# A change to a kernel

A Trainium2 kernel in raw Bass. Each change is traced through the code before it is run; then its result is given, and at the end why.

## The inputs

From the reference program:

~~~python
D_MODEL = 1024
BATCH = 1
SEQ = 512
DEPTH = 2
D_MIX = 1024
DA_HEADS = 4
DA_HEAD_DIM = 64
DA_V_DIM = 2 * DA_HEAD_DIM
DA_QK = DA_HEADS * 2 * DA_HEAD_DIM
DA_WIDTH = DA_HEADS * DA_V_DIM
HG_HEADS = 4
HG_K_DIM = 128
HG_V_DIM = 128
HG_K = HG_HEADS * HG_K_DIM
HG_WIDTH = HG_HEADS * HG_V_DIM
IN_SIZES = (DA_QK, DA_QK, DA_WIDTH, HG_K, HG_K, HG_K, HG_WIDTH, HG_WIDTH)
D_IN = DA_QK * 2 + DA_WIDTH + HG_K * 3 + HG_WIDTH * 2
D_FF = 2816
CONV_WIDTH = 3
ROPE_THETA = 10000.0
Q_BLOCK = 128
CHUNK = 64
EPS = 1e-6
EXP_CLAMP = 30.0
kernel_name = "hybrid_diffattn_hgrn2_convglu_encoder"
_drawn_inputs = setup_inputs
def setup_inputs(seed: int = 0) -> dict:
    key = jax.random.key(seed)
    ks = jax.random.split(key, 24)
    f32 = jnp.float32
    nrm = lambda k, shape, scale: jax.random.normal(k, shape, f32) * scale
    gain = lambda k, shape: 1.0 + 0.02 * jax.random.normal(k, shape, f32)
    x = jax.random.normal(ks[0], (BATCH, SEQ, D_MODEL), f32)
    offsets = jax.random.randint(ks[1], (BATCH, 1), 0, 1024, dtype=jnp.int32)
    positions = (jnp.arange(SEQ, dtype=jnp.int32)[None, :] + offsets).astype(jnp.int32)
    return {
        "x": x,
        "positions": positions,
        "mix_norm_g": gain(ks[2], (DEPTH, D_MODEL)),
        "w_in": nrm(ks[3], (DEPTH, D_MODEL, D_IN), D_MODEL ** -0.5),
        "q_norm_g": gain(ks[4], (DEPTH, DA_HEAD_DIM)),
        "k_norm_g": gain(ks[5], (DEPTH, DA_HEAD_DIM)),
        "lam_q1": nrm(ks[6], (DEPTH, DA_HEAD_DIM), 0.1),
        "lam_k1": nrm(ks[7], (DEPTH, DA_HEAD_DIM), 0.1),
        "lam_q2": nrm(ks[8], (DEPTH, DA_HEAD_DIM), 0.1),
        "lam_k2": nrm(ks[9], (DEPTH, DA_HEAD_DIM), 0.1),
        "diff_out_g": gain(ks[10], (DEPTH, DA_V_DIM)),
        "hg_lb_logits": nrm(ks[11], (DEPTH, 2, HG_K), 0.5),
        "hg_out_g": gain(ks[12], (DEPTH, HG_V_DIM)),
        "w_out": nrm(ks[13], (DEPTH, D_MIX, D_MODEL), D_MIX ** -0.5),
        "ffn_norm_g": gain(ks[14], (DEPTH, D_MODEL)),
        "w_up": nrm(ks[15], (DEPTH, D_MODEL, 2 * D_FF), D_MODEL ** -0.5),
        "conv_w": nrm(ks[16], (DEPTH, CONV_WIDTH, 2 * D_FF), CONV_WIDTH ** -0.5),
        "conv_b": nrm(ks[17], (DEPTH, 2 * D_FF), 0.02),
        "w_down": nrm(ks[18], (DEPTH, D_FF, D_MODEL), D_FF ** -0.5),
    }
def setup_inputs(seed=0):
    import zlib
    import numpy as np
    out = dict(_drawn_inputs(seed))
    spreads = {}
    factors = {'q_norm_g': 4.876,
     'k_norm_g': 4.176,
     'lam_q2': 5.402,
     'diff_out_g': 3.582,
     'hg_out_g': 5.563,
     'ffn_norm_g': 2.987,
     'conv_b': 3.035}
    for name, (base, spread) in spreads.items():
        noise = np.random.default_rng([zlib.crc32(name.encode()), seed]).standard_normal(out[name].shape)
        drawn = base * np.exp(spread * noise) if base else spread * noise
        out[name] = __import__('jax').numpy.asarray(drawn.astype(out[name].dtype))
    for name, factor in factors.items():
        out[name] = (out[name] * factor).astype(out[name].dtype)
    return out
~~~

## The kernel

This version passes the check below. Parts that the changes do not touch are left out, as marked.

~~~python
from contextlib import ExitStack
import numpy as np
import concourse.bass as bass
from concourse import mybir
F32 = mybir.dt.float32
F32R = mybir.dt.float32r
I32 = mybir.dt.int32
U8 = mybir.dt.uint8
ALU = mybir.AluOpType
ACT = mybir.ActivationFunctionType
AX = mybir.AxisListType
P = 128
D = 1024
S = 512
DEPTH = 2
HEADS = 4
# ... lines 17 to 19 left out
KT = D // P
TT = S // P
FT = DFF // P
UNIT = KT * P
# ... lines 24 to 27 left out
UNITS = U_DOWN + N_DOWN
ROWS = FT - 4
U_TAIL = U_DOWN + ROWS
PARTS = {"dq": 0, "dk": 1, "dv": 2, "hq": 3, "zf": 4, "zb": 5, "hi": 6, "hg": 7}
ORDER = [("zf", 0), ("zf", 1), ("zb", 0), ("zb", 1), ("hq", 0), ("hq", 1),
         ("zf", 2), ("zf", 3), ("zb", 2), ("zb", 3), ("hi", 0), ("hi", 1),
         ("dk", 0), ("dq", 0), ("dv", 0), ("hq", 2), ("hq", 3),
         ("dk", 1), ("dq", 1), ("dv", 1), ("dk", 2), ("dq", 2), ("dv", 2), ("hi", 2),
         ("dk", 3), ("dq", 3), ("dv", 3), ("hi", 3), ("hg", 0), ("hg", 1), ("hg", 2), ("hg", 3)]
SLOTS = N_IN + N_OUT
AT = {unit: u for u, unit in enumerate(ORDER)}
GATES = [unit for unit in ORDER if unit[0] in ("zf", "zb")]
ROPES = [unit for unit in ORDER if unit[0] in ("dk", "dq")]
# ... lines 41 to 45 left out
FIRST_ITEM, FIRST_STEP = 7, 17
STATS = {13: ("dk", 0), 14: ("dq", 0), 18: ("dk", 1), 19: ("dq", 1), 20: ("hgo", 0), 21: ("dk", 2), 22: ("dq", 2),
         23: ("hgo", 1), 24: ("dao", 0), 25: ("dk", 3), 26: ("dq", 3), 27: ("dao", 1), 30: ("dao", 2),
# ... lines 49 to 56 stand in the diff
def step_of(s):
    a = s - FIRST_STEP
    return a if 0 <= a < STEPS else None
def tokens_of(s):
    return ORDER[s - 1] if 0 < s <= N_IN and ORDER[s - 1][0] in ("hi", "dv") else None
def bank6_uses():
    uses = []
# ... lines 64 to 75 stand in the diff
LEAD_HIGH = 6
C_IDENT = 0
C_MEAN_D = C_IDENT + P
C_MEAN_H = C_MEAN_D + P
C_FREQ = C_MEAN_H + P
C_LAM = C_FREQ + 1
C_OML = C_LAM + DEPTH
C_EPS = C_OML + DEPTH
C_LN8 = C_EPS + 1
NC = C_LN8 + 1
R_MIXG, R_FFNG, R_QG, R_KG, R_DAG, R_HGG = 0, 8, 16, 17, 18, 19
R_LAM = 20
R_QS, R_KS = 24, 25
R_CONV = 26
NR = R_CONV + 8 * (FT + 2)
class Signal:
    def __init__(self, sem, per):
        self.sem, self.per = sem, per
    def at(self, layer, n, step=None):
        at = layer * self.per + n
        return self.sem, at if step is None else step + at
class Chain:
    def __init__(self, eng, sem, base=0):
        self.eng, self.sem, self.base, self.n = eng, sem, base, 0
# ... lines 100 to 103 left out
def build(nc, xT, wts, cst, msk, par, lbl, pos, outT):
    ctx = ExitStack()
    mix = ExitStack()
    heads = ExitStack()
    ffn = ExitStack()
    def sb(name, shape, dt=F32, scope=ctx):
        return scope.enter_context(nc.sbuf_tensor(name, shape, dt))
    def sem(name):
        return ctx.enter_context(nc.semaphore(name))
    def signal(name, per):
        return Signal(sem(name), per)
    with ctx:
# ... lines 116 to 120 left out
        dag = sb("dag", [P, 1])
# ... lines 122 to 130 left out
        sq = sb("sq", [P, 2, S])
        rstd = sb("rstd", [P, 2, S])
        tmp = sb("tmp", [P, 2, S])
        cosT = sb("cosT", [P, S])
# ... lines 135 to 141 stand in the diff
        KTOK = sb("KTOK", [P, 2, 2, TT - 1, P], F32, mix)
        ST = sb("ST", [P, 2, 2, TT - 1, P], F32, mix)
        QQ = sb("QQ", [P, 2, HEADS * S], F32, mix)
        T = sb("T", [P, 2, HEADS * S], F32, mix)
        HI = sb("HI", [P, TT, S], F32, mix)
        V = sb("V", [P, TT, S], F32, mix)
        QO = sb("QO", [P, HEADS, S], F32, mix)
        K2 = sb("K2", [P, 2, S], F32, mix)
        E = sb("E", [P, 2, S], F32, mix)
        wT = sb("wT", [P, 2, TT, P], F32, mix)
# ... lines 152 to 156 left out
        yH = sb("yH", [P, KT, S], F32R, heads)
        yL = sb("yL", [P, KT, S], F32R, heads)
        heads.close()
# ... lines 160 to 166 left out
        ang, turns, big, wrap = (V[:, n, :] for n in range(4))
        posi = W[:].bitcast(I32)
        B6 = len(BANK6)
# ... lines 170 to 184 left out
        hL_ready = signal("hL_ready", 16)
        unit_ev = signal("unit_ev", N_IN)
        z_sig = signal("z_sig", 8)
        z_done = signal("z_done", 8)
        bank6_full = signal("bank6_full", B6)
# ... lines 190 to 198 stand in the diff
        tot_ready = signal("tot_ready", 14)
        lv_mm = signal("lv_mm", 32)
# ... lines 201 to 208 left out
        sc_mm = signal("sc_mm", STEPS)
        neg_max = signal("neg_max", STEPS)
# ... lines 211 to 217 stand in the diff
        yL_ready = signal("yL_ready", KT)
        wo_done = signal("wo_done", 3)
# ... lines 220 to 241 left out
        def cst_at(c, n=P):
            return C[:, c:c + n]
        def blocks(v, h):
            return v.rearrange("p (n two h) -> p n two h", two=2, h=h)
        def head(t, plane, hd, i=0, n=TT):
            return t[:, plane, hd * S + i * P:hd * S + (i + n) * P]
# ... lines 248 to 263 left out
        def crossing(t, hd, i, h, left, n=1):
# ... lines 265 to 269 left out
        def out_head(kind, hd):
            return head(QQ, 0, hd) if kind == "hgo" else QO[:, hd, :]
# ... lines 272 to 274 left out
        def low(dve, l, k, n, col):
            dve.wait_ge(*hH_ready.at(l, 8 * n + k + 1))
            dve.scalar_tensor_tensor(hL[:, k, :], x[:, k, :], R[:, col + k:col + k + 1], hH[:, k, :].bitcast(F32),
                                     ALU.mult, ALU.subtract).then_inc(hL_ready.sem, 1)
        def square_of(k):
            return rstd[:, 0, :] if k == 0 else (sq, tmp)[(k - 1) // 2 % 2][:, (k - 1) % 2, :]
        def add_square(eng, l, k, n):
# ... lines 282 to 284 left out
            eng.tensor_tensor(square_of(0), square_of(0), square_of(k), ALU.add).then_inc(sq_added.sem, 1)
        def load_params(sp_, row):
            sp_.dma_start(R[:], par[row].rearrange("a p n -> (a p) n")).then_inc(par_in.sem, 16)
        lraw, le, lp = sm[:, 0:2, :], sm[:, 2:4, :], sm[:, 4:6, :]
        lmax, lsum = sm[:, 6, :], sm[:, 7, :]
        with nc.Block() as block:
            @block.sync
            def _(sp_):
# ... lines 293 to 308 left out
                def swap(l, n):
                    kind, hd = ROPES[n]
                    tile = K2 if kind == "dk" else QO
                    at = hd % 2 if kind == "dk" else hd
                    sp_.wait_ge(*unit_ev.at(l, AT[ROPES[n]] + 1))
                    if n >= 2:
                        sp_.wait_ge(*scaled.at(l, JOB[ROPES[n - 2]] + 1))
# ... lines 316 to 395 left out
            def _(pe):
                for l in range(DEPTH):
# ... lines 398 to 401 left out
                    def mean(n):
                        pe.wait_ge(*sq_added.at(l, 7 * n + 7))
                        pe.matmul(bank[5][:], cst_at(C_MEAN_D), square_of(0), start=True, stop=True).then_inc(sq_mean.sem, 1)
                    def lambdas():
                        pe.wait_ge(*lam_set.at(l, 1))
                        pe.matmul(bank[3][:, 0:2], cst_at(C_MEAN_D), lamc[:, 0:2], start=True, stop=True)\
                          .then_inc(lam_sum.sem, 1)
                    def column(u, out, ks, fresh=None):
                        for k in ks:
                            if fresh is not None:
# ... lines 412 to 414 left out
                    def bank6(use):
                        if BANK6[use]:
                            pe.wait_ge(*bank6_free.at(l, BANK6[use]))
                    def to_tokens(unit):
                        pe.wait_ge(*unit_ev.at(l, AT[unit] + 1))
                        bank6(("tokens", unit))
                        for i in range(TT):
                            m = pe.transpose(bank[6][:, i * P:i * P + P], ev[:, i * P:i * P + P], cst_at(C_IDENT))
                        m.then_inc(bank6_full.sem, 1)
# ... lines 424 to 431 stand in the diff
                            to_keys(pair, lv - TURN_F)
                        if lv == CARRY:
# ... lines 434 to 439 left out
                        elif n == 0:
                            pe.wait_ge(*lam_exp.at(l, 1))
                        for r in range(2):
                            hd, b = 2 * pair + r, bank[2 + r]
# ... lines 444 to 446 left out
                            elif lv == 1:
# ... lines 448 to 450 left out
                            for i in range(TT):
                                o = b[:, i * P:i * P + P]
                                if lv == 0:
                                    m = pe.matmul(o, kx[:, r, i * P:i * P + P], head(QQ, 1, hd, i, 1),
# ... lines 455 to 461 left out
                    def to_keys(pair, d):
                        if d == 0:
                            pe.wait_ge(*hg_k.at(l, 7 * pair + 7))
                        for r in range(2):
# ... lines 466 to 469 left out
                            for n, i in enumerate(carried(d)):
                                m = pe.transpose(bank[2 + r][:, n * P:n * P + P], head(KK, d, 2 * pair + r, i, 1),
                                                 cst_at(C_IDENT))
                            m.then_inc(kt_mm.sem, 1)
                    def carry(pair, d):
                        if d == 0:
                            pe.wait_ge(*bank6_free.at(l, BANK6[("tokens", ("hi", 2 * pair + 1))] + 1))
                        for r in range(2):
# ... lines 478 to 482 left out
                            for n, i in enumerate(carried(d)):
                                m = pe.matmul(bank[2 + r][:, n * P:n * P + P], KTOK[:, r, d, n, :], HI[:, i, hd * P:hd * P + P],
                                              start=True, stop=True)
                            m.then_inc(kv_mm.sem, 1)
                    def gather(pair):
                        pe.wait_ge(*hg_q.at(l, 9 * pair + 9))
                        for r in range(2):
                            hd = 2 * pair + r
# ... lines 491 to 501 stand in the diff
                        if qt == 0:
                            pe.wait_ge(*scaled.at(l, JOB[("dq", hd)] + 1))
                        if a:
                            pe.wait_ge(*exps.at(l, a))
                        for c in range(2):
                            r = slice(HD * c, HD * c + HD)
                            m = pe.matmul(bank[4 + c][:], QO[r, hd, qt * P:qt * P + P], K2[r, hd % 2, :],
                                          start=True, stop=True)
                        m.then_inc(sc_mm.sem, 1)
                    def turn(a):
                        bank6(("turn", a))
                        pe.wait_ge(*w_ready.at(l, a + 1))
                        for k in range(TT):
                            m = pe.transpose(bank[6][:, k * P:k * P + P], W[:, k * P:k * P + P], cst_at(C_IDENT))
                        m.then_inc(bank6_full.sem, 1)
                    def values(a):
                        hd, qt = divmod(a, 4)
                        pe.wait_ge(*bank6_free.at(l, BANK6[("turn", a)] + 1))
# ... lines 520 to 526 stand in the diff
                        if half == 0:
                            if u == 0 and l:
                                pe.wait_ge(*x_upd.at(l - 1, KT + 5))
# ... lines 530 to 543 left out
                    def out_half(u, half):
# ... lines 545 to 547 left out
                        if j < 4:
                            p = 2 * j + half
                            pe.wait_ge(*yL_ready.at(l, p + 1))
                            for m_ in range(4):
                                if p == 0:
                                    if m_ == 0:
                                        pe.wait_ge(*oh_ready.at(l, HEADS))
                                    if m_ >= 2:
                                        pe.wait_ge(*unit_ev.at(l, N_IN - 3 + m_))
                                m = triple(bank[X_BANK[m_]][:], u % 2, half * S + m_ * P, yH[:, p, :], yL[:, p, :],
                                           p == 0, p == KT - 1)
                                if p == KT - 1 and m_ < 3:
                                    m.then_inc(wo_done.sem, 1)
                        else:
# ... lines 562 to 568 stand in the diff
                            m.then_inc(w_used.sem, 1)
                    if l == 0:
                        pe.wait_ge(cst_in, 16)
                    for s in range(SLOTS):
                        if item_of(s) is not None:
                            item(item_of(s))
                        if step_of(s) is not None:
                            scores(step_of(s))
                        if tokens_of(s) is not None:
# ... lines 578 to 593 stand in the diff
                            values(step_of(s - 1))
                    pe.wait_ge(*x_upd.at(l, 4))
                    def pair(i, q, first):
                        for c in range(2):
                            u = U_UP + 2 * q + c
                            b = bank[2 * q + c]
# ... lines 600 to 637 left out
            def _(act):
# ... lines 639 to 644 left out
                for l in range(DEPTH):
                    eps = cst_at(C_EPS, 1)
# ... lines 647 to 661 left out
                    def root(n):
                        act.wait_ge(*sq_mean.at(l, n + 1))
                        act.activation(rms[:], bank[5][:], ACT.Ln, bias=eps).then_inc(rms_ln.sem, 1)
                        act.wait_ge(*rms_ln.at(l, n + 1))
                        act.activation(rms[:], rms[:], ACT.Exp, scale=-0.5).then_inc(rms_ready.sem, 1)
                    def logs():
# ... lines 668 to 679 stand in the diff
                    def stat_square(job):
                        kind, hd = job
                        src = sq[:, JOB[job] % 2, :]
                        if kind in ("dk", "dq"):
                            act.wait_ge(*unit_ev.at(l, AT[job] + 1))
                            of = rope_tile(kind, hd)
                        elif job == ("dao", HEADS - 1):
                            act.wait_ge(*pv_mm.at(l, STEPS))
                            of = bank[7][:]
                        else:
# ... lines 690 to 695 stand in the diff
                        act.activation(k, z, ACT.Sigmoid, scale=-1.0)
                        act.activation(z, z, ACT.Sigmoid).then_inc(z_sig.sem, 1)
                    def tokens(unit):
                        kind, hd = unit
                        use = BANK6[("tokens", unit)]
                        act.wait_ge(*bank6_full.at(l, use + 1))
                        dst = HI if kind == "hi" else V
                        act.activation(dst[:, :, hd * P:(hd + 1) * P], bank[6][:].rearrange("p (i c) -> p i c", i=TT), ACT.Copy)\
                           .then_inc(bank6_free.sem, 1)
                    def item(n):
                        pair, lv = divmod(n, PAIR_ITEMS)
                        if lv == 0:
                            for r in range(2):
# ... lines 709 to 711 left out
                                act.activation(diag(r), bank[2 + r][:].rearrange("p (i t) -> p i t", i=TT), ACT.Copy)\
                                   .then_inc(a_cp.sem, 1)
                        if lv in (TURN_F, TURN_B):
                            d = lv - TURN_F
                            for r in range(2):
# ... lines 717 to 719 left out
                                act.activation(KTOK[:, r, d, :, :].rearrange("p n c -> p (n c)"), bank[2 + r][:, 0:3 * P], ACT.Copy)\
                                   .then_inc(kt_ready.sem, 1)
                        if lv <= 6:
# ... lines 723 to 726 left out
                            act.activation(kx[:].rearrange("p r t -> p (r t)").rearrange("p (n two h) -> p n two h", two=2, h=h),
                                           crossing(KK, 2 * pair, 0, h, 0, 2 * TT), ACT.Copy).then_inc(kx_ready.sem, 1)
                    def recurrent_out(pair):
                        for r in range(2):
                            act.wait_ge(*av_mm.at(l, 2 * pair + r + 1))
                            act.activation(head(QQ, 0, 2 * pair + r), bank[2 + r][:], ACT.Copy).then_inc(oh_ready.sem, 1)
                    def back(a):
                        use = BANK6[("turn", a)]
                        act.wait_ge(*bank6_full.at(l, use + 1))
                        if a >= 2:
                            act.wait_ge(*pv_mm.at(l, a - 1))
                        act.activation(wT[:, a % 2, :, :], bank[6][:].rearrange("p (k q) -> p k q", k=TT), ACT.Copy)\
                            .then_inc(bank6_free.sem, 1)
                    def exponentials(a):
# ... lines 741 to 743 left out
                        for c in range(2):
                            e = act.activation(E[:, c, :], bank[4 + c][:], ACT.Exp,
                                               bias=sm[:, a, c:c + 1], accum_out=sm[:, a, 2 + c:3 + c])
                        e.then_inc(exps.sem, 1)
                    def head_out(hd):
                        act.wait_ge(*pv_mm.at(l, 4 * hd + 4))
# ... lines 750 to 758 stand in the diff
                            act.wait_ge(*unit_ev.at(l, AT[("hg", hd)] + 1))
                            act.activation(gs(hd), gs(hd), ACT.Silu).then_inc(gs_done.sem, 1)
                        logs()
                    def norm_tile(k):
                        act.wait_ge(*x_upd.at(l, k + 1))
                        act.activation(hH[:, k, :], x[:, k, :], ACT.Identity,
                                       scale=R[:, R_FFNG + k:R_FFNG + k + 1]).then_inc(hH_ready.sem, 1)
                        square(l, 1, k)
                    if l == 0:
                        for k in range(KT):
                            act.wait_ge(x_in[k], 16)
                            input_high(act, k)
                        high_now(1)
# ... lines 772 to 777 stand in the diff
                            if l == 0:
                                for k in range(4, KT):
# ... lines 780 to 782 left out
                            if l == 0:
                                act.wait_ge(pre_dve, 2 * DEPTH)
                                act.activation(le, le, ACT.Exp).then_inc(pre_act, 1)
                            act.wait_ge(*lam_sum.at(l, 1))
# ... lines 787 to 800 stand in the diff
                            tokens(tokens_of(s))
                        if s == 12:
                            if l == 0:
                                act.wait_ge(angles, 1)
# ... lines 805 to 814 stand in the diff
                            back(step_of(s - 1))
                        if step_of(s) is not None:
                            exponentials(step_of(s))
                        if item_of(s) is not None and item_of(s) % PAIR_ITEMS == OUT:
# ... lines 819 to 831 left out
                    def pair(i, q, first):
                        for c, dst in enumerate((ua, uv)):
# ... lines 834 to 838 left out
                            act.activation(dst[:, q, :], uu[:, q, c, :], ACT.Identity, bias=cw[:, q, 4 * c + 3:4 * c + 4],
                                           scale=cw[:, q, 4 * c + 1:4 * c + 2]).then_inc(conv_init.sem, 1)
# ... lines 841 to 869 left out
            def _(dve):
# ... lines 871 to 877 left out
                def split(u):
                    dve.wait_ge(*w_high.at(0, u + 1))
                    dve.tensor_tensor(wL[:, u, :], raw[:, u, :], wH[:, u, :].bitcast(F32), ALU.subtract).then_inc(w_split.sem, 1)
# ... lines 881 to 895 left out
                for l in range(DEPTH):
                    dve.wait_ge(*par_in.at(l, 16))
                    lv4 = R[:, R_LAM:R_LAM + 4].rearrange("p (a b) -> p a b", b=2)
                    dve.tensor_tensor(lamc[:, 0:2], lv4[:, :, 0], lv4[:, :, 1], ALU.mult).then_inc(lam_set.sem, 1)
# ... lines 900 to 940 left out
                    def evict(u):
                        kind, hd = ORDER[u]
# ... lines 943 to 953 left out
                        elif kind == "hg":
# ... lines 955 to 959 left out
                        else:
                            dst = ev[:]
                            before = [v for v in range(u) if ORDER[v][0] in ("hi", "dv")]
                            if before:
                                dve.wait_ge(*bank6_full.at(l, BANK6[("tokens", ORDER[before[-1]])] + 1))
                        if u == 0:
                            dve.wait_ge(*rms_ready.at(l, 1))
                        dve.tensor_tensor(dst, unit_bank(u)[:], rms[:], ALU.mult).then_inc(unit_ev.sem, 1)
                    def rope(n):
                        kind, hd = ROPES[n]
                        j = JOB[ROPES[n]]
                        t, q, other = tmp[:, n % 2, :], rope_tile(kind, hd), swp[:, n % 2, :]
                        gain, gain_s = (R_QG, R_QS) if kind == "dq" else (R_KG, R_KS)
                        dve.wait_ge(*unit_ev.at(l, AT[ROPES[n]] + 1))
                        if n == 0 and l == 0:
                            dve.wait_ge(tables, 1)
                        ch(dve.scalar_tensor_tensor(t, q, R[:, gain:gain + 1], cosT[:], ALU.mult, ALU.mult))
                        dve.wait_ge(*swapped[n % 2].at(l, 64 * (n // 2 + 1)))
                        ch(dve.scalar_tensor_tensor(other, other, R[:, gain_s:gain_s + 1], sinT[:], ALU.mult, ALU.mult))
                        dve.wait_ge(*squared.at(l, j + 1))
# ... lines 980 to 1003 stand in the diff
                        kind, hd = GATES[i]
                        d = 0 if kind == "zf" else 1
                        n = 4 * d + hd
                        f, k, t = head(T, d, hd), head(KK, d, hd), tmp[:, i % 2, :]
                        dve.wait_ge(*z_sig.at(l, i + 1))
                        ch(dve.scalar_tensor_tensor(t, f, e30, k, ALU.mult, ALU.min))
                        ch(dve.scalar_tensor_tensor(f, t, lb[:, n:n + 1], f, ALU.mult, ALU.add))
                        ch(dve.tensor_scalar(f, f, 1.0, None, ALU.min))
                        dve.tensor_scalar(k, k, omlb[:, n:n + 1], None, ALU.mult).then_inc(z_done.sem, 1)
                    def prep(pair):
# ... lines 1014 to 1020 left out
                        ch(dve.tensor_tensor(kx[:].rearrange("p a t -> p (a t)"), KK[:, 0, cols], KK[:, 1, cols], ALU.add))
                        dve.wait_ge(*unit_ev.at(l, AT[("hq", 2 * pair + 1)] + 1))
                        dve.tensor_tensor(QQ[:, 0, cols], QQ[:, 1, cols], T[:, 1, cols], ALU.mult).then_inc(hg_q.sem, 1)
                    def masked(pair, lv):
                        m = M[:, (lv - 1) * P:lv * P].rearrange("p (o t) -> p o t", o=1).to_broadcast([P, TT, P])
# ... lines 1026 to 1033 left out
                    def grow(pair, lv):
                        cols = slice(pair * 2 * S, (pair + 1) * 2 * S)
                        if lv == 0:
                            dve.wait_ge(*hg_q.at(l, 9 * pair + 1))
                            dve.wait_ge(*lv_mm.at(l, 16 * pair + 2))
                            dve.tensor_tensor(QQ[:, 1, cols], QQ[:, 1, cols], T[:, 0, cols], ALU.mult).then_inc(hg_q.sem, 1)
# ... lines 1040 to 1080 left out
                    def combine(a):
# ... lines 1082 to 1084 left out
                        ch(dve.tensor_scalar(E[:, 0, :], E[:, 0, :], sm[:, a, 4:5], None, ALU.mult))
                        if a:
                            dve.wait_ge(*bank6_full.at(l, BANK6[("turn", a - 1)] + 1))
                        dve.scalar_tensor_tensor(W[:], E[:, 1, :], sm[:, a, 6:7], E[:, 0, :], ALU.mult, ALU.add)\
                           .then_inc(w_ready.sem, 1)
                    for s in range(N_IN + 4):
# ... lines 1091 to 1094 left out
                        if s == 4:
                            dve.wait_ge(*lam_exp.at(l, 1))
                            ch(dve.tensor_tensor(lamc[:, 6:7], lamc[:, 3:4], lamc[:, 2:3], ALU.subtract))
                            ch(dve.tensor_tensor(lamc[:, 7:8], lamc[:, 6:7], lamc[:, 4:5], ALU.subtract))
                        n = item_of(s)
                        if n is not None and n % PAIR_ITEMS == OUT:
                            states(n // PAIR_ITEMS, 1)
                        if step_of(s - 1) is not None:
                            combine(step_of(s - 1))
                        if n is not None:
# ... lines 1105 to 1107 left out
                            if 1 <= lv <= 7:
                                masked(pair, lv)
                            if lv == CARRY:
# ... lines 1111 to 1116 stand in the diff
                            if OUT_HEADS[p][0] == "hgo":
                                gating(OUT_HEADS[p][1])
                        if l and 0 < s <= N_IN and ORDER[s - 1] in GATES:
# ... lines 1120 to 1135 stand in the diff
                        if m_ < 3:
                            dve.wait_ge(*wo_done.at(l, m_ + 1))
                        else:
                            dve.wait_ge(*w_used.at(l, U_OUT + m_ + 1))
                        dve.tensor_tensor(x[:, m_, :], x[:, m_, :], bank[X_BANK[m_]][:], ALU.add).then_inc(x_upd.sem, 1)
# ... lines 1141 to 1144 left out
                    for q in range(2):
                        ch(dve.tensor_copy(cw[:, q, :], R[:, R_CONV + 8 * q:R_CONV + 8 * q + 8]))
                    dve.wait_ge(*rms_ready.at(l, 2))
                    def pair(i, q, first, own):
                        for c in range(2):
                            dve.wait_ge(*w_used.at(l, U_UP + 2 * q + c + 1, i * 4))
                            dve.tensor_tensor(uu[:, q, c, :], bank[2 * q + c][:], rms[:], ALU.mult).then_inc(up_ev.sem, 1)
                        for c, dst in enumerate((ua, uv)):
                            w = lambda n: cw[:, q, 4 * c + n:4 * c + n + 1]
                            dve.wait_ge(*conv_init.at(l, 2 * q + c + 1, i * 4))
                            own(dve.scalar_tensor_tensor(dst[:, q, 1:S], uu[:, q, c, 0:S - 1], w(0), dst[:, q, 1:S],
                                                         ALU.mult, ALU.add))
                            dve.scalar_tensor_tensor(dst[:, q, 0:S - 1], uu[:, q, c, 1:S], w(2), dst[:, q, 0:S - 1],
                                                     ALU.mult, ALU.add).then_inc(conv_done.sem, 1)
                        dve.wait_ge(*silu_done.at(l, q + 1, i * 2))
                        dve.wait_ge(*conv_done.at(l, 2 * q + 2, i * 4))
                        dve.tensor_tensor(gt[:, q, :], ua[:, q, :], uv[:, q, :], ALU.mult).then_inc(g_ready.sem, 1)
# ... lines 1162 to 1177 left out
                    for m_ in range(KT):
                        j, c = divmod(m_, 2)
                        dve.wait_ge(*(w_used.at(l, U_TAIL + j + 1) if c else wd_done.at(l, j + 1)))
                        dve.tensor_tensor(x[:, m_, :], x[:, m_, :], bank[m_][:], ALU.add).then_inc(x_upd.sem, 1)
# ... lines 1182 to 1206 left out
def kernel(**inputs):
# ... lines 1208 to 1218 left out
    wts = np.ascontiguousarray(np.concatenate([w_in, w_out_l, w_out_r, w_up, w_down[:, :ROWS], tail],
                                              axis=1).reshape(DEPTH * UNITS, P, UNIT))
# ... lines 1221 to 1245 left out
~~~

## The check

Each version is built for the chip and then run in the instruction-level simulator with its race detector on. The run must end, and the outputs must be finite and agree with the reference within bounds. A version can fail by a data race, a semaphore race, a deadlock, NaN or inf, wrong values, a read of memory that it has not written, or a refusal by the build. The simulator fills memory that was never written with NaN and refuses most reads of bytes that still belong to an earlier tile. The race detector takes semaphore waits and drains, with what follows from them, as order. Queue order serves between TensorE's matmuls and transposes, except in the row-tile case below; on another engine it does not order a compute instruction's write after an earlier compute instruction's read, whatever the distance. It also counts as data races, when nothing orders them, two engines on one PSUM bank and 32-partition quadrant, reads included; two matmuls from different row tiles of one tiling mode into one bank and quadrant; and two Pool instructions in which different Q7 cores both read or both write the same 16 partitions, the cores being counted from each operand's start partition. A wait on an engine's compute instruction covers its earlier compute instructions. Most reads of SBUF or PSUM bytes last written under another tensor's name are refused, padding included.

## Change 1, to the kernel above

~~~diff
--- before.py
+++ after.py
@@ -49,8 +49,12 @@
          31: ("hgo", 2), 32: ("hgo", 3), 34: ("dao", 3)}
 JOB = {job: j for j, job in enumerate(STATS.values())}
 OUT_HEADS = [("dao", 0), ("dao", 1), ("dao", 2), ("hgo", 0), ("hgo", 1), ("hgo", 2), ("hgo", 3), ("dao", 3)]
-FINISH = {31: (0, 1), 32: (2, 3), 33: (4, 5), 34: (6, 7)}
+FINISH = {31: (0, 1), 32: (2, 3), 33: (4, 5), 34: (6,), 35: (7,)}
 LATE = 34
+OF_HEADS = ("hgo", "dao")
+LAST_HEAD = ("dao", HEADS - 1)
+SCALED = {s if s == LATE else s + 1: job for s, job in STATS.items() if job[0] in OF_HEADS}
+TURNED = {job: j for j, job in enumerate(SCALED.values())}
 def item_of(s):
     n = s - FIRST_ITEM
     return n if 0 <= n < ITEMS else None
@@ -64,12 +68,12 @@
     for s in range(SLOTS):
         if tokens_of(s) is not None:
             uses.append(("tokens", tokens_of(s)))
-        if s == LATE:
-            uses.append(("stat", STATS[s]))
         if step_of(s - 1) is not None:
             uses.append(("turn", step_of(s - 1)))
-        if s in STATS and s != LATE:
+        if s in STATS and STATS[s][0] not in OF_HEADS:
             uses.append(("stat", STATS[s]))
+        if s in SCALED:
+            uses.append(("heads", SCALED[s]))
     return {use: i for i, use in enumerate(uses)}
 BANK6 = bank6_uses()
 X_BANK = [2, 3, 0, 1, 4, 5, 7, 6]
@@ -135,7 +139,9 @@
         sinT = sb("sinT", [P, S])
         C = sb("C", [P, NC])
         R = sb("R", [P, NR])
-        sb("back", [P, 24])
+        sums = sb("sums", [P, 2, TT])
+        root_of = sb("root_of", [P, 2, TT])
+        sb("back", [P, 8])
         bank = [ctx.enter_context(nc.psum_tensor(f"bank{i}", [P, S], F32)) for i in range(8)]
         KK = sb("KK", [P, 2, HEADS * S], F32, mix)
         A = sb("A", [P, 2, TT, P], F32, mix)
@@ -190,9 +196,10 @@
         bank6_free = signal("bank6_free", B6)
         swapped = [signal(f"swapped{c}", 4 * 64) for c in range(2)]
         squared = signal("squared", 16)
-        rstd_ln = signal("rstd_ln", 16)
+        rstd_ln = signal("rstd_ln", 2 * HEADS)
         rstd_ready = signal("rstd_ready", 16)
         scaled = signal("scaled", 16)
+        summed = signal("summed", 2 * HEADS)
         hg_q = signal("hg_q", 18)
         hg_k = signal("hg_k", 14)
         kx_ready = signal("kx_ready", 14)
@@ -211,7 +218,7 @@
         exps = signal("exps", STEPS)
         w_ready = signal("w_ready", STEPS)
         pv_mm = signal("pv_mm", STEPS)
-        od_ready = signal("od_ready", HEADS)
+        od_ready = signal("od_ready", HEADS - 1)
         gs_done = signal("gs_done", HEADS)
         gated = signal("gated", HEADS)
         yH_ready = signal("yH_ready", KT)
@@ -424,8 +431,14 @@
                     def stat(job):
                         pe.wait_ge(*squared.at(l, JOB[job] + 1))
                         bank6(("stat", job))
-                        pe.matmul(bank[6][:], cst_at(C_MEAN_H if job[0] in ("dk", "dq") else C_MEAN_D), sq[:, JOB[job] % 2, :],
-                                  start=True, stop=True).then_inc(bank6_full.sem, 1)
+                        pe.matmul(bank[6][:], cst_at(C_MEAN_H), sq[:, JOB[job] % 2, :], start=True, stop=True)\
+                          .then_inc(bank6_full.sem, 1)
+                    def to_columns(job):
+                        pe.wait_ge(*scaled.at(l, JOB[job] + 1))
+                        bank6(("heads", job))
+                        for i in range(TT):
+                            m = pe.transpose(bank[6][:, i * P:i * P + P], out_head(*job)[:, i * P:i * P + P], cst_at(C_IDENT))
+                        m.then_inc(bank6_full.sem, 1)
                     def item(n):
                         pair, lv = divmod(n, PAIR_ITEMS)
                         if lv in (TURN_F, TURN_B):
@@ -491,11 +504,11 @@
                             pe.wait_ge(*st_ready.at(l, 4 * pair + 2 + r + 1))
                             for i in range(TT):
                                 o = bank[2 + r][:, i * P:i * P + P]
-                                pe.matmul(o, HI[:, i, hd * P:hd * P + P], A[:, r, i, :], start=True, stop=False)
+                                pe.matmul(o, A[:, r, i, :], HI[:, i, hd * P:hd * P + P], start=True, stop=False)
                                 if i > 0:
-                                    m = pe.matmul(o, ST[:, r, 0, i - 1, :], head(QQ, 1, hd, i, 1), start=False, stop=i == TT - 1)
+                                    m = pe.matmul(o, head(QQ, 1, hd, i, 1), ST[:, r, 0, i - 1, :], start=False, stop=i == TT - 1)
                                 if i < TT - 1:
-                                    m = pe.matmul(o, ST[:, r, 1, TT - 2 - i, :], head(QQ, 0, hd, i, 1), start=False, stop=True)
+                                    m = pe.matmul(o, head(QQ, 0, hd, i, 1), ST[:, r, 1, TT - 2 - i, :], start=False, stop=True)
                             m.then_inc(av_mm.sem, 1)
                     def scores(a):
                         hd, qt = divmod(a, 4)
@@ -520,7 +533,7 @@
                         if a and qt == 0:
                             pe.wait_ge(*od_ready.at(l, hd))
                         for k in range(TT):
-                            m = pe.matmul(bank[7][:, qt * P:qt * P + P], V[:, k, hd * P:hd * P + P], wT[:, a % 2, k, :],
+                            m = pe.matmul(bank[7][:, qt * P:qt * P + P], wT[:, a % 2, k, :], V[:, k, hd * P:hd * P + P],
                                           start=k == 0, stop=k == TT - 1)
                         m.then_inc(pv_mm.sem, 1)
                     def unit_half(u, half):
@@ -562,7 +575,7 @@
                             if half == 0 and j < 6:
                                 pe.wait_ge(*exps.at(l, STEPS))
                             elif half == 0:
-                                pe.wait_ge(*((od_ready.at(l, HEADS)) if j == 6 else bank6_free.at(l, B6)))
+                                pe.wait_ge(*(scaled.at(l, len(JOB)) if j == 6 else bank6_free.at(l, B6)))
                             for p in range(4 * half, 4 * half + 4):
                                 m = triple(bank[X_BANK[j]][:], u % 2, p * P, yH[:, p, :], yL[:, p, :], p == 0, p == KT - 1)
                         if half:
@@ -578,16 +591,16 @@
                             to_tokens(tokens_of(s))
                         half = unit_half if s < N_IN else out_half
                         half(s, 0)
-                        if s == LATE:
-                            stat(STATS[s])
                         n = item_of(s)
                         if n is not None and n % PAIR_ITEMS == OUT:
                             gather(n // PAIR_ITEMS)
                         if step_of(s - 1) is not None:
                             turn(step_of(s - 1))
                         half(s, 1)
-                        if s in STATS and s != LATE:
+                        if s in STATS and STATS[s][0] not in OF_HEADS:
                             stat(STATS[s])
+                        if s in SCALED:
+                            to_columns(SCALED[s])
                         if n is not None and n % PAIR_ITEMS == CARRY:
                             carry(n // PAIR_ITEMS, 1)
                         if step_of(s - 1) is not None:
@@ -668,12 +681,18 @@
                         nc.scalar.preload_act_table_set("natural_log_exp_and_others")
                     def fin(job):
                         j = JOB[job]
+                        if j >= 2:
+                            act.wait_ge(*scaled.at(l, j - 1))
+                        if job[0] in OF_HEADS:
+                            r = root_of[:, j % 2, :]
+                            act.wait_ge(*summed.at(l, TURNED[job] + 1))
+                            act.activation(r, sums[:, j % 2, :], ACT.Ln, bias=eps, scale=1.0 / P).then_inc(rstd_ln.sem, 1)
+                            act.wait_ge(*rstd_ln.at(l, TURNED[job] + 1))
+                            act.activation(r, r, ACT.Exp, scale=-0.5).then_inc(rstd_ready.sem, 1)
+                            return
                         r = rstd[:, j % 2, :]
                         act.wait_ge(*bank6_full.at(l, BANK6[("stat", job)] + 1))
-                        if j >= 2:
-                            act.wait_ge(*scaled.at(l, j - 1))
-                        act.activation(r, bank[6][:], ACT.Ln, bias=eps, scale=1.0 if job[0] in ("dk", "dq") else float(D // P))\
-                           .then_inc(bank6_free.sem, 1)
+                        act.activation(r, bank[6][:], ACT.Ln, bias=eps).then_inc(bank6_free.sem, 1)
                         act.wait_ge(*bank6_free.at(l, BANK6[("stat", job)] + 1))
                         act.activation(r, r, ACT.Exp, scale=-0.5, bias=cst_at(C_LN8, 1) if job[0] == "dq" else 0.0)\
                            .then_inc(rstd_ready.sem, 1)
@@ -690,6 +709,11 @@
                             act.wait_ge(*(oh_ready if kind == "hgo" else od_ready).at(l, hd + 1))
                             of = out_head(kind, hd)
                         act.activation(src, of, ACT.Square).then_inc(squared.sem, 1)
+                    def columns_out(job):
+                        kind, hd = job
+                        act.wait_ge(*bank6_full.at(l, BANK6[("heads", job)] + 1))
+                        gain = R[:, R_HGG:R_HGG + 1] if kind == "hgo" else dag[:, 0:1]
+                        act.activation(out_head(kind, hd), bank[6][:], ACT.Identity, scale=gain).then_inc(bank6_free.sem, 1)
                     def gate(i):
                         z, k = (head(t, 0 if GATES[i][0] == "zf" else 1, GATES[i][1]) for t in (T, KK))
                         act.wait_ge(*unit_ev.at(l, AT[GATES[i]] + 1))
@@ -750,9 +774,13 @@
                         act.activation(QO[:, hd, :], bank[7][:], ACT.Copy).then_inc(od_ready.sem, 1)
                     def high_out(p):
                         kind, hd = OUT_HEADS[p]
+                        if OUT_HEADS[p] == LAST_HEAD:
+                            act.wait_ge(*bank6_full.at(l, BANK6[("heads", LAST_HEAD)] + 1))
+                            act.activation(yH[:, p, :], bank[6][:], ACT.Identity, scale=dag[:, 0:1]).then_inc(yH_ready.sem, 1)
+                            return
                         if p == 0:
                             act.wait_ge(*kt_mm.at(l, 8))
-                        act.wait_ge(*(gated.at(l, hd + 1) if kind == "hgo" else scaled.at(l, JOB[(kind, hd)] + 1)))
+                        act.wait_ge(*(gated.at(l, hd + 1) if kind == "hgo" else bank6_free.at(l, BANK6[("heads", (kind, hd))] + 1)))
                         act.activation(yH[:, p, :], out_head(kind, hd), ACT.Copy).then_inc(yH_ready.sem, 1)
                     def silus(first, end):
                         for hd in range(first, end):
@@ -772,6 +800,8 @@
                         for k in range(4):
                             square(l, 0, k)
                     for s in range(SLOTS):
+                        if s == LATE + 1:
+                            high_out(KT - 1)
                         if s:
                             high_now(s + 1)
                         if s == 1:
@@ -787,14 +817,14 @@
                             act.activation(lamc[:, 2:4], bank[3][:, 0:2], ACT.Exp, scale=0.5 * D).then_inc(lam_exp.sem, 1)
                         if s - 1 in STATS and s - 1 != LATE:
                             fin(STATS[s - 1])
+                        if s - 1 in SCALED and s - 1 != LATE:
+                            columns_out(SCALED[s - 1])
                         a = s - FIRST_STEP - 5
                         done = a // 4 if 0 <= a < STEPS and a % 4 == 0 else None
                         if done is not None and s != LATE:
                             head_out(done)
                         if s in STATS:
                             stat_square(STATS[s])
-                        if s == LATE:
-                            head_out(done)
                         if 0 < s <= N_IN and ORDER[s - 1] in GATES:
                             gate(GATES.index(ORDER[s - 1]))
                         if tokens_of(s) is not None:
@@ -805,10 +835,11 @@
                                 act.activation(cosT[:], turns, ACT.Sin)
                                 act.activation(sinT[:], ang, ACT.Sin).then_inc(tables, 1)
                             logs()
+                        if s == LATE:
+                            fin(STATS[LATE])
                         for p in FINISH.get(s, ()):
-                            if s == LATE and p == KT - 1:
-                                fin(STATS[LATE])
-                            high_out(p)
+                            if p < KT - 1:
+                                high_out(p)
                         if item_of(s) is not None:
                             item(item_of(s))
                         if step_of(s - 1) is not None:
@@ -980,24 +1011,32 @@
                         ch(dve.tensor_tensor(q, t, other, ALU.add))
                         dve.wait_ge(*rstd_ready.at(l, j + 1))
                         dve.tensor_tensor(q, q, rstd[:, j % 2, :], ALU.mult).then_inc(scaled.sem, 1)
+                    def add_up(job):
+                        j = JOB[job]
+                        dve.wait_ge(*squared.at(l, j + 1))
+                        dve.tensor_reduce(sums[:, j % 2, :], sq[:, j % 2, :].rearrange("p (i c) -> p i c", i=TT), axis=AX.X, op=ALU.add)\
+                           .then_inc(summed.sem, 1)
                     def norm(job):
-                        kind, hd = job
                         j = JOB[job]
-                        o = out_head(kind, hd)
+                        o = out_head(*job)
+                        of = bank[7][:] if job == LAST_HEAD else o
                         dve.wait_ge(*rstd_ready.at(l, j + 1))
-                        if job == ("dao", HEADS - 1):
-                            dve.wait_ge(*od_ready.at(l, HEADS))
-                        gain = R[:, R_HGG:R_HGG + 1] if kind == "hgo" else dag[:, 0:1]
-                        dve.scalar_tensor_tensor(o, o, gain, rstd[:, j % 2, :], ALU.mult, ALU.mult).then_inc(scaled.sem, 1)
+                        rows = root_of[:, j % 2, :].rearrange("p (i o) -> p i o", o=1).to_broadcast([P, TT, P])
+                        dve.tensor_tensor(o.rearrange("p (i c) -> p i c", i=TT), of.rearrange("p (i c) -> p i c", i=TT), rows, ALU.mult)\
+                           .then_inc(scaled.sem, 1)
                     def gating(hd):
                         o = head(QQ, 0, hd)
                         dve.wait_ge(*gs_done.at(l, hd + 1))
-                        dve.wait_ge(*scaled.at(l, JOB[("hgo", hd)] + 1))
+                        dve.wait_ge(*bank6_free.at(l, BANK6[("heads", ("hgo", hd))] + 1))
                         dve.tensor_tensor(o, o, gs(hd), ALU.mult).then_inc(gated.sem, 1)
                     def low_out(p):
                         if p == 0:
                             dve.wait_ge(*oh_ready.at(l, HEADS))
                         dve.wait_ge(*yH_ready.at(l, p + 1))
+                        if OUT_HEADS[p] == LAST_HEAD:
+                            dve.scalar_tensor_tensor(yL[:, p, :], bank[6][:], dag[:, 0:1], yH[:, p, :].bitcast(F32),
+                                                     ALU.mult, ALU.subtract).then_inc(yL_ready.sem, 1)
+                            return
                         dve.tensor_tensor(yL[:, p, :], out_head(*OUT_HEADS[p]), yH[:, p, :].bitcast(F32), ALU.subtract)\
                            .then_inc(yL_ready.sem, 1)
                     def forget(i):
@@ -1111,6 +1150,8 @@
                                 states(pair, 0)
                         if step_of(s) is not None:
                             row_max(step_of(s))
+                        if s in SCALED and s != LATE:
+                            norm(SCALED[s])
                         if n is not None:
                             grow(pair, lv)
                         for p in FINISH.get(s, ()):
@@ -1120,16 +1161,15 @@
                             forget(GATES.index(ORDER[s - 1]))
                         if s in (6, 18):
                             prep(s // 18)
+                        if s == LATE:
+                            add_up(STATS[s])
+                            norm(STATS[s])
                         for p in FINISH.get(s, ()):
-                            if s != LATE or p < KT - 1:
-                                low_out(p)
-                        job = STATS[LATE] if s == LATE else STATS.get(s - 1) if s - 1 != LATE else None
-                        if job in ROPES:
-                            rope(ROPES.index(job))
-                        elif job is not None:
-                            norm(job)
-                        if s == LATE:
-                            low_out(KT - 1)
+                            low_out(p)
+                        if STATS.get(s - 1) in ROPES:
+                            rope(ROPES.index(STATS[s - 1]))
+                        if s in STATS and s != LATE and STATS[s][0] in OF_HEADS:
+                            add_up(STATS[s])
                         if l == 0 and s in (2, 4, 5):
                             rotary((2, 4, 5).index(s))
                     for m_ in range(KT):
~~~

### Trace

1. The hunks, in order.
- Constants: FINISH puts p=6 at 34 and p=7 at 35; adds OF_HEADS, LAST_HEAD, SCALED, TURNED.
- `bank6_uses`: stat uses only for dk/dq, plus ("heads", job) uses.
- SBUF: `sums`, `root_of`, smaller `back`.
- Signals: `rstd_ln` per 8, new `summed`, `od_ready` per 3.
- PE: `stat` for ropes only, new `to_columns` into bank 6; `gather` and `values` swap operands; out unit j==6 waits on `scaled`; slot order changes.
- ACT: `fin` splits, `columns_out` added, `high_out` reads bank 6 for the last head, slot order changes.
- DVE: `add_up`, a new `norm`, changed `gating` and `low_out`, slot order changes.

2. Space: `sums` takes 2*4*4 = 32 bytes, `root_of` 32 and `back` 32, against the old 96. The sum is unchanged, so it closes.

3. Indices. STATS in order gives JOB: dk0 0, dq0 1, dk1 2, dq1 3, hgo0 4, dk2 5, dq2 6, hgo1 7, dao0 8, dk3 9, dq3 10, dao1 11, dao2 12, hgo2 13, hgo3 14, dao3 15. SCALED is 21 hgo0, 24 hgo1, 25 dao0, 28 dao1, 31 dao2, 32 hgo2, 33 hgo3, 34 dao3. No key collides, and TURNED runs 0 to 7 in add_up order. With `ROPES` at s+1, `scaled` increments in JOB order (21 j4, 22 j5, 23 j6, 24 j7, 25 j8, 26 j9, and so on), so `scaled.at(l, JOB+1)` keeps its meaning.

4. Layout. `pe.matmul(o, A[:, r, i, :], HI[...])` computes lhsT.T @ rhs, so the output is now [token, channel] per block, as it is for the two ST terms and for `values`. Row sums over c with `scale=1.0 / P` give the mean square. `norm` broadcasts one root per token and block, `to_columns` transposes each 128 block, and the gain is then per partition, which is the channel. The values are consistent. `norm` for dao3 has one PSUM input, within the Trainium skill's PSUM page limit of one PSUM tensor input per VectorE instruction.

5. Do the small buffers race? `add_up` j writes `sums[j%2]` after `squared` j+1. ACT issued the Ln of job j-2 before that Square, and a wait covers earlier instructions. `root_of[j%2]` is rewritten after `act.wait_ge(*scaled.at(l, j - 1))`, which is job j-2 finished. `sq[j%2]` is rewritten by ACT after `fin(j-2)` has waited on `summed` or, for a rope, on bank 6 full. The Ln and the Exp on `r` are separated by the `rstd_ln` wait. These close.

6. Bank 6 order on PE. In a slot the PE code does tokens, turn, stat, to_columns; `bank6_uses` lists the same order. At s=21: turn 3, stat dk2, heads hgo0. ACT frees turn 3 in slot 21 by `back`, and in slot 22 does `fin(dk2)` before `columns_out(hgo0)`. `to_columns` waits for `scaled` 5 from DVE's `norm` in slot 21, whose root comes from ACT's `fin(hgo0)`, also slot 21 and early. No cycle shows.

7. Slot 34. ACT: `columns_out(hgo3)`, `stat_square(dao3)` after pv_mm 16, `fin(dao3)`, `high_out(6)`. DVE: gating hgo3, `add_up`, `norm(dao3)`, `low_out(6)`. PE at the end: `to_columns(dao3)`. ACT's Square reads bank 7, and DVE reads it only after `squared`. Slot 35: ACT's `high_out(7)` waits for bank 6 full, and DVE's `low_out(7)` waits for yH_ready 8 before its own bank 6 read. DVE's loop `range(N_IN + 4)` reaches 35. Head outputs before the last happen at s=22, 26, 30, so `od_ready` gets 3 per layer, matching its new period. All of this closes.

8. Does every bank 6 use still release the bank? Uses per layer: tokens for 4 hi and 4 dv = 8; turns 16; stats 8; heads 8. B6 = 40; before, it was 8 + 16 + 16 = 40. The increments of `bank6_free`:
- `tokens`: `.then_inc(bank6_free.sem, 1)`, 8.
- `back`: 16.
- `fin` for ropes: 8. For a head job it increments `rstd_ln` and `rstd_ready` and returns.
- `columns_out`: guarded by `if s - 1 in SCALED and s - 1 != LATE`, so keys 21, 24, 25, 28, 31, 32, 33: 7.
- ("heads", dao3): its readers are `high_out`, which ends `.then_inc(yH_ready.sem, 1)`, and `low_out`, which ends `.then_inc(yL_ready.sem, 1)`. Neither raises `bank6_free`.
The total is 39, where the old version had 8 + 16 + 16 = 40.

9. Who waits for 40? The PE line is `pe.wait_ge(*((scaled.at(l, len(JOB)) if j == 6 else bank6_free.at(l, B6)))`, in substance; for j == 7, half 0, it still asks `bank6_free.at(0, 40)`. That is the unit whose output is `bank[X_BANK[7]]`, bank 6, at slot 39 (32 input units, then j 0 to 7). Before the change the Ln of the dao3 stat was the 40th increment. Now the count stands at 39 with the dao3 heads use as index 39.

10. Could a later increment meet the wait? The next `bank6_free` increments are those of layer 1, whose ACT work there needs bank 6 filled by PE. PE runs in program order and is parked at this wait, so it never fills the bank. The x updates for m_ = 7 need `w_used` of this unit, so DVE stops as well. An unseen line raising `bank6_free` would have made the former count 41 against a period of 40; the printed increments already accounted for all 40, so none is indicated.

11. Even past that point, layer 1's `bank6(use)` waits would be one short, since the period is B6. The bank 7 wait `scaled.at(l, 16)` at j == 6 is met by 16 jobs, so j == 6 proceeds and the stop is exactly at j == 7.

12. Does anything fail before slot 39? Races on bank 6, bank 7 and the small tiles closed in steps 5 to 7, and the operands are legal. The missing release of the last heads use is met on every schedule: PE waits for 40 and the semaphore stays at 39. The forecast is a hang in layer 0, at the last output unit.

Verdict before the run: it deadlocks (chance of passing: 4 in 100).

### Result

The version deadlocked.

~~~text
DeadlockException: Deadlock detected!
simulate(): machine quiescent with 48 timeline(s) still parked — deadlock:
  core 0 I-2760: parked on SemWait { wait: SyncWait { sync_type: semaphore, id: 121, ant_name: Some("bank6_free"), wait_mode: sem_ge_imm, wait_value: Some(40), wait_reg: None }, receive_overhead_ns: 29 }
  core 0 I-2777: parked on Devi
~~~

## Trying a fix

Steps 8 and 9 found it: semaphore 121, `bank6_free`, stays at 39 against the wait value 40 because the dao3 use is released through `yL_ready`. Printed waits must take that release, and the layer period must become 39; the message's tail is cut.

~~~diff
--- before.py
+++ after.py
@@ -194,5 +194,5 @@
         z_done = signal("z_done", 8)
         bank6_full = signal("bank6_full", B6)
-        bank6_free = signal("bank6_free", B6)
+        bank6_free = signal("bank6_free", B6 - 1)
         swapped = [signal(f"swapped{c}", 4 * 64) for c in range(2)]
         squared = signal("squared", 16)
@@ -576,5 +576,5 @@
                                 pe.wait_ge(*exps.at(l, STEPS))
                             elif half == 0:
-                                pe.wait_ge(*(scaled.at(l, len(JOB)) if j == 6 else bank6_free.at(l, B6)))
+                                pe.wait_ge(*(scaled.at(l, len(JOB)) if j == 6 else yL_ready.at(l, KT)))
                             for p in range(4 * half, 4 * half + 4):
                                 m = triple(bank[X_BANK[j]][:], u % 2, p * P, yH[:, p, :], yL[:, p, :], p == 0, p == KT - 1)
~~~

DVE's last `low_out` follows ACT's bank 6 read through `yH_ready`, so `yL_ready` 8 covers both readers before PE overwrites the bank. Period 39 matches the increments, and layer 1's use n waits for 39 + n. The dao3 use is last, so no later use in its layer needs the missing count. The remaining risk is a left-out wait on `bank6_free` with `B6`, or a hidden fault in the second half. Chance of passing: 86 in 100.

The patched version passed the check.

The pass confirms the release path and the period, tested together; the patched version was not run on a chip. It cures the fault and gives up no part of the change. The new `yL_ready.at(l, KT)` adds no order: TensorE already waited for `yL_ready` 8 at j == 3, p == 7. Simply dropping the wait at j == 7 would serve equally. The left-out `B6` wait named as a risk did not show.

## Why change 1 failed

The rule comes from the code and the message: a wait beyond the increments that can arrive never ends. Before the change, the Ln in `fin` released bank 6 for every statistic, the last one included. The Trainium skill's page on debugging hangs lists unsatisfiable semaphore waits as a cause, so a chip would hang too (not run).

The trace in hindsight. The forecast was right. Steps 8 to 10 decided it and hold. The 16 turns, and slot 39 in step 9, lean on `STEPS` and `SLOTS`, whose full values stand in left-out lines; the printed loops agree with them. Step 11's remark on layer 1 was not run in the failing version; `B6 - 1` in the patched version fits it. The closures in steps 5 to 7 are supported, since the patched version passes with those lines kept.

To carry over. When a change takes an increment away from a counted semaphore, as by moving the last reader of a shared PSUM bank to a different completion signal, recount its increments against its per-layer period and against every wait on it.
